# A change to a kernel

A Trainium2 kernel in raw Bass. Each change is traced through the code before it is run; then its result is given, and at the end why.

## The inputs

From the reference program:

~~~python
D_MODEL = 1024
BATCH = 1
SEQ = 1024
DEPTH = 1
HEAD_DIM = 64
D_MIX = D_MODEL
D_ATTN = D_MIX // 2
D_SGU = D_MIX - D_ATTN
N_ATTN_HEADS = D_ATTN // HEAD_DIM
N_SGU_GROUPS = D_SGU // HEAD_DIM
SGU_GROUP_DIM = D_SGU // N_SGU_GROUPS
D_IN_PROJ = 3 * D_ATTN + 2 * D_SGU
DILATED_BRANCHES = ((128, 1), (512, 4), (2048, 16))
SGU_CHUNK = 128
D_FF = 4 * D_MODEL
N_REL_BUCKETS = 32
REL_MAX_DISTANCE = 1024
RMS_EPS = 1e-6
LN_EPS = 1e-5
NEG_INF = -1e30
N_HEADS = 8
N_KV_HEADS = 2
ATTN_WIDTH = N_HEADS * HEAD_DIM
CONV_CH = D_MODEL - ATTN_WIDTH
N_IDX_HEADS = 8
IDX_DIM = 64
TOPK_MAX = 256
CONV_K = 31
D_FF_2 = 4 * D_MODEL
ROPE_THETA = 500000.0
Q_BLOCK = 128
EPS = 1e-6
SPLITS = (ATTN_WIDTH, N_KV_HEADS * HEAD_DIM, N_KV_HEADS * HEAD_DIM,
          N_IDX_HEADS * IDX_DIM, IDX_DIM, N_IDX_HEADS, 2 * CONV_CH)
D_IN = ATTN_WIDTH + 4 * N_KV_HEADS * HEAD_DIM // 2 + N_IDX_HEADS * IDX_DIM + IDX_DIM + N_IDX_HEADS + 2 * CONV_CH
_drawn_inputs = setup_inputs
def setup_inputs(seed=0):
    out = dict(first_inputs(seed))
    for name, value in second_inputs(seed + 1).items():
        if name != "x":
            out[name + "_2"] = value
    return out
def setup_inputs(seed=0):
    import zlib
    import numpy as np
    out = dict(_drawn_inputs(seed))
    spreads = {}
    factors = {'sgu_ln_b': 5.699,
     'b_ada_2': 6.038,
     'g_mix_2': 8.0,
     'conv_b_2': 56.694,
     'conv_norm_g_2': 44.689,
     'conv_norm_b_2': 64.0,
     'g_mlp_2': 8.0,
     'g_final_2': 8.408}
    for name, (base, spread) in spreads.items():
        noise = np.random.default_rng([zlib.crc32(name.encode()), seed]).standard_normal(out[name].shape)
        drawn = base * np.exp(spread * noise) if base else spread * noise
        out[name] = __import__('jax').numpy.asarray(drawn.astype(out[name].dtype))
    for name, factor in factors.items():
        out[name] = (out[name] * factor).astype(out[name].dtype)
    return out
~~~

## The kernel

This version passes the check below. Parts that the changes do not touch are left out, as marked.

~~~python
from contextlib import ExitStack
import numpy as np
import concourse.bass as bass
from concourse import mybir
F32 = mybir.dt.float32
F32R = mybir.dt.float32r
U32 = mybir.dt.uint32
U8 = mybir.dt.uint8
I32 = mybir.dt.int32
ACT = mybir.ActivationFunctionType
ALU = mybir.AluOpType
AX = mybir.AxisListType
P = 128
S = 1024
D = 1024
KT_N = D // P
HALF = 512
NT = S // P
DH = 64
HEADS = 8
ATT = HEADS * DH
D_FF = 4 * D
GROUPS = D_FF // D
TOPK = 256
TOPK_TILE = TOPK // P
CONV_K = 31
PAD = CONV_K - 1
SGU_G = 8
FAR = -1e30
HIGHEST = 3.4028234e38
# ... lines 31 to 59 left out
A_XT = A_WLO + 8192
A_XH = A_XT + 32768
A_XL = A_XH + 32768
A_R = A_XL + 32768
N_STRIP = 512
N_TABLE = 2 * S + 2 * N_STRIP
N_SCORE = sum(P * (i + 1) for i in range(TOPK_TILE, NT))
def score_at(i):
    return sum(P * (j + 1) for j in range(TOPK_TILE, i))
# ... lines 69 to 90 left out
    def __init__(self, sem, n=0):
        self.sem, self.n = sem, n
# ... lines 93 to 95 left out
    def wait(self, eng, by=0):
        self.n += by
        if self.n > 0:
            eng.wait_ge(self.sem, self.n)
def build(nc, slabs, ada, xT, vecs, lnrow, sgu_wT, rel_bias, positions, consts, hot, outT, dbg=None):
    ctx = ExitStack()
    def at(name, shape, off, dt=F32):
        return nc.alloc_sbuf_tensor_at(name, shape, dt, offset=off)
    def sem(name):
        return ctx.enter_context(nc.semaphore(name))
    vec = at("vec", [P, N_VEC], A_VEC)
    cst = at("cst", [P, N_CONST], A_CONST)
    ident, swap, ones, flip = (cst[:, n * P:(n + 1) * P] for n in range(4))
    freq = cst[:, 4 * P:4 * P + 1]
    small_at = [A_SMALL]
    def small(name, n, dt=F32):
        t = at(name, [P, n], small_at[0], dt)
        small_at[0] += -(-4 * n // 32) * 32
        assert small_at[0] <= A_RAW
        return t
# ... lines 116 to 118 left out
    XT = at("XT", [P, KT_N, S], A_XT)
    XH = at("XH", [P, KT_N, S], A_XH, F32R)
    XL = at("XL", [P, KT_N, S], A_XL, F32R)
# ... lines 122 to 147 left out
    QA = [at(f"QA{b}", [P, S], A_XH + 8192 + 4096 * b) for b in range(2)]
    QR = [at("QR0", [P, S], A_XH, F32R), at("QR1", [P, S], A_R, F32R)]
    KR = [at("KR0", [P, S], A_XH + 4096, F32R), at("KR1", [P, S], A_R + 16384, F32R)]
    PT = [at(f"PT{b}", [P, HALF], A_XL + 2048 * b) for b in range(4)]
# ... lines 152 to 160 stand in the diff
    USQ = at("USQ", [P, S], A_R + 65536 + 4096)
    RBS = at("RBS", [P, S], A_R + 65536 + 4096)
    ADA = [at(f"ADA{b}", [P, KT_N, P], A_R + 65536 + 8192 + 4096 * b) for b in range(2)]
    RED = [at(f"RED{b}", [P, P], A_R + 65536 + 16384 + 512 * b) for b in range(2)]
# ... lines 165 to 171 stand in the diff
    MASK01 = at("MASK01", [P, 3 * P], o); o += 4 * 3 * P
    A_COS = o
    COS = at("COS", [P, S], o); o += 4096
    SIN = at("SIN", [P, S], o); o += 4096
# ... lines 176 to 188 stand in the diff
    SIG = at("SIG", [P, S], o); o += 4096
# ... lines 190 to 195 stand in the diff
    x_spill = nc.dram_tensor("x_spill", [D, S], F32, kind="Internal").ap()
    tab_spill = nc.dram_tensor("tab_spill", [HEADS * N_TABLE], F32, kind="Internal").ap()
    tiled = lambda t: t.rearrange("(k p) t -> p k t", p=P)
    xT_v, spill_v, out_v = tiled(xT), tiled(x_spill), tiled(outT)
    RB = small("RB", 8)
    var = small("var", NT)
    root = small("root", NT)
# ... lines 203 to 212 stand in the diff
    scl = small("scl", 16)
    silc = small("silc", 8)
    wi = small("wi", NT * 8)
    NQ = NT - TOPK_TILE
    sgn = small("sgn", NQ)
    need = small("need", NQ)
    most = small("most", NQ)
    cnt = small("cnt", NQ)
    keep = small("keep", NQ, U32)
    mag = small("mag", NQ, U32)
    cand = small("cand", NQ, U32)
    thr = small("thr", NQ)
# ... lines 225 to 233 left out
    x_hi, x_split = sem("x_hi"), sem("x_split")
    turned_in, turned, turn_out = sem("turned_in"), sem("turned"), sem("turn_out")
# ... lines 236 to 242 stand in the diff
    zeros_set = sem("zeros_set")
    values_ready = sem("values_ready")
    guard_scores, guard_taken = sem("guard_scores"), sem("guard_taken")
    row_ready, row_made = sem("row_ready"), sem("row_made")
# ... lines 247 to 254 stand in the diff
    xre_loaded = [sem(f"xre_loaded{b}") for b in range(4)]
    xt_ready = sem("xt_ready")
# ... lines 257 to 262 left out
    swapped, roped = sem("swapped"), sem("roped")
    raw_copied = sem("raw_copied")
    ki_doubled, wi_turned, wi_ready = sem("ki_doubled"), sem("wi_turned"), sem("wi_ready")
    idx_scores, idx_relu, idx_added, idx_masked = sem("idx_scores"), sem("idx_relu"), sem("idx_added"), sem("idx_masked")
    v2_turned, v2_ready = sem("v2_turned"), sem("v2_ready")
    cu_raw, sig_ready, glu_ready = sem("cu_raw"), sem("sig_ready"), sem("glu_ready")
    conv_ready, conv_mean, conv_centred = sem("conv_ready"), sem("conv_mean"), sem("conv_centred")
    cand_ready, act_counted = sem("cand_ready"), sem("act_counted")
    cleared, out_stored, mask01 = sem("cleared"), sem("out_stored"), sem("mask01")
    def V(name, k=0):
        c = VCOL[name] + k
# ... lines 274 to 285 stand in the diff
    def halves(h):
        a, b = slice(0, DH), slice(DH, P)
        return (b, a) if h % 2 else (a, b)
    GUARD_AHEAD = 12
    GUARD_EARLY = 10
    PV_BEHIND = 3
# ... lines 292 to 295 left out
    def far_keys(back, tile):
        c, a = divmod(tile, 2)
        first = S - 1 - c - 4 * (P * a + P - 1)
# ... lines 299 to 316 left out
    def slabs_of(eng, g0, first, last, body):
        pairs = (last - first) // 2
# ... lines 319 to 346 left out
    def _(pool):
# ... lines 348 to 441 left out
        for b in range(2):
            pool.wait_ge(ada_loaded[b], 16 * 24)
            pool.tensor_tensor(ADA[b][:, :, :], ADA[b][:, :, :],
                               silc[:, :].unsqueeze(2).broadcast_to([P, KT_N, P]), ALU.mult).then_inc(ada_prod, 1)
# ... lines 446 to 450 left out
        pool.wait_ge(x_split, 32)
        pool.wait_ge(spilled, 32)
        pool.dma_start(POSI[:, :], positions.broadcast_to([P, S])).then_inc(pos_loaded, 16)
        pool.memset(CU[:, :, 0:PAD], 0.0).then_inc(pool_seq, 1); pseq.n += 1
        pool.memset(MASK01[:, :], 0.0).then_inc(pool_seq, 1); pseq.n += 1
        pseq.wait(pool)
        for c in (0, 2):
            pool.affine_select(out=MASK01[:, c * P:(c + 1) * P], in_=MASK01[:, c * P:(c + 1) * P], compare_op=ALU.is_ge,
                               fill=-FAR, base=0, pattern=[[-1, P]], channel_multiplier=1).then_inc(mask01, 1)
        pool.wait_ge(roped, 1)
        pool.dma_start(KI[DH:P, :], KI[0:DH, :]).then_inc(ki_doubled, 16)
        for n, i in enumerate(range(TOPK_TILE, NT)):
            pool.wait_ge(idx_added, HEADS * (n + 1))
# ... lines 464 to 470 stand in the diff
            pool.dma_start(out_v[:, k, :], XT[:, k, :]).then_inc(out_stored, 16)
        pool.wait_ge(out_stored, 16 * KT_N)
    @block.scalar
    def _(act):
        aseq = Tally(act_seq)
# ... lines 476 to 478 left out
        def hi(g, b, h):
# ... lines 480 to 482 left out
            act.activation(whi[b][:, :, :].rearrange("p k n -> p (k n)"), raw[b][:, :], ACT.Copy).then_inc(hi_ready, 1)
        def hi_next(g, b, h):
            hi(g + 1, 1 - b, h + (1 if b else 0))
        def square(k, src, wait, sq=SQ):
            act.wait_ge(*wait)
# ... lines 488 to 496 left out
        def splits(n, dst, bias=None, func=ACT.Identity, scale=None):
            for k in range(n):
                t_hf.wait(act, 1)
                act.activation(XH[:, dst + k, :], HF[k % 2][:, :], ACT.Identity,
                               bias=bias(k) if bias else 0.0).then_inc(x_hi, 1)
# ... lines 502 to 570 left out
        def inverse(h):
            own, other = halves(h)
# ... lines 573 to 577 left out
        def dilated_attention():
# ... lines 579 to 583 left out
            for n in range(NT * HEADS):
# ... lines 585 to 588 left out
                act.activation(PT[n % 4][:, :], PT[n % 4][:, :], ACT.Exp).then_inc(pt_ready, 1)
# ... lines 590 to 599 left out
            sums_copy(HEADS - 1)
            inverse(HEADS - 1)
        def attended(k):
# ... lines 603 to 631 stand in the diff
                act.activation(XH[:, k0 + k, :], TPf[(base + k) % 2], ACT.Copy).then_inc(x_hi, 1)
        act.wait_ge(slab_done, 1 + OUT1)
        round_pair(0)
        turned_hi(4, 4, 16)
        dilated_attention()
        for k in range(2, 4):
            act.wait_ge(st_ready, NT * HEADS)
# ... lines 639 to 691 left out
        def step(m, func=ACT.Copy, scale=1.0, dst=None, waits=()):
# ... lines 693 to 703 left out
        for i in range(TOPK_TILE, NT):
            for h in range(HEADS):
                act.wait_ge(idx_scores, n + 1)
                if n >= 2:
                    act.wait_ge(idx_added, n - 1)
                act.activation(T2[n % 2][:, 0:P * (i + 1)], Gf[n % 2][:, 0:P * (i + 1)], ACT.Relu,
                               scale=DH ** -0.5).then_inc(idx_relu, 1)
                n += 1
        act.wait_ge(idx_added, HEADS * NQ)
        t_bit, t_counted = Tally(cand_ready), Tally(act_counted)
        def count_signs(bits):
            for _ in range(bits):
                t_bit.wait(act, 1)
                for n in ACT_TILES:
                    w = P * (TOPK_TILE + n + 1)
                    if t_counted.n >= 2:
                        act.wait_ge(act_counted, t_counted.n - 1)
                    t_counted.inc(act.activation((TK1, TK2)[t_counted.n % 2][:, 0:w],
# ... lines 722 to 727 stand in the diff
            else:
                j, gate = divmod(m - S_CONV, 2)
                if gate:
                    step(m, dst=SIG[:, :], func=ACT.Sigmoid, waits=[(glu_ready, j)] if j else [])
# ... lines 732 to 748 stand in the diff
            t_sqi.inc(act.activation(SQ2[j % 2][:, :], YC[:, j, :], ACT.Square))
        norm_root()
        for j in range(4):
            t_hf.wait(act, 1)
            if j >= 2:
                act.wait_ge(x_split, 36 + j - 1)
            act.activation(HC[j % 2][:, :], YC[:, j, :], ACT.Silu, scale=V("conv_g", j),
                           bias=V("conv_nb", j)).then_inc(act_seq, 1)
            aseq.n += 1
            aseq.wait(act)
            act.activation(XH[:, 4 + j, :], HC[j % 2][:, :], ACT.Copy).then_inc(x_hi, 1)
# ... lines 760 to 765 left out
    def _(pe):
# ... lines 767 to 795 left out
        def norm(tiles=KT_N, ssq=SSQ, dg=DG):
# ... lines 797 to 851 left out
        def turn_mixed(src, n, base, xbase, between=None):
            for k in range(n):
                if between:
                    between(k)
                if k >= 2:
                    pe.wait_ge(x_split, xbase + k - 1)
                for t in range(NT):
                    last = pe.transpose(TP[(base + k) % 2][:, t // 4, (t % 4) * P:(t % 4 + 1) * P], src(k, t), ident)
                last.then_inc(turned, 1)
# ... lines 861 to 1006 left out
        for i in range(TOPK_TILE, NT):
            for h in range(HEADS):
                at_p = slice((h % 2) * DH, (h % 2 + 1) * DH)
                if n >= 2:
                    pe.wait_ge(idx_relu, n - 1)
                for c in range(0, i + 1, 4):
                    cw = min(4, i + 1 - c) * P
                    last = pe.matmul(G[n % 2][:, c // 4, 0:cw], QI[at_p, h // 2, i * P:(i + 1) * P],
                                     KI[at_p, c * P:c * P + cw], start=True, stop=True)
                last.then_inc(idx_scores, 1)
                n += 1
        pe.wait_ge(idx_relu, n)
        for m in range(5, 19):
            g = IN2 + m
            product(g, g % 2, g // 2, XH, XL)
            if 6 <= m <= 10:
                swap_pairs(m - 1)
            if m == 11:
                pe.wait_ge(psum_free[(g - 1) % 2], (g - 1) // 2 + 2)
# ... lines 1026 to 1089 stand in the diff
                                 start=(j == 0), stop=(j == 3))
        last.then_inc(conv_mean, 1)
        norm(4, SSQ2, DG2)
        product(OUT2, OUT2 % 2, OUT2 // 2, XH, XL, x_split, 32)
# ... lines 1094 to 1098 left out
    def _(dve):
# ... lines 1100 to 1104 left out
        def seq(ins):
            d.inc(ins)
            d.wait(dve)
# ... lines 1108 to 1128 left out
        def norm(width, eps, tiles=KT_N, sq=SQ, ssq=SSQ, dg=DG, first=0):
# ... lines 1130 to 1156 left out
        def residual(src, gain, n0, behind=None):
# ... lines 1158 to 1167 left out
        for b, made in enumerate((Gf[0], Gf[1], TPf[0])):
# ... lines 1169 to 1206 left out
        def turned_values(j):
            for which in (1, 0):
                dve.wait_ge(turned, 8 + 2 * j + 2 - which)
                dve.tensor_copy(VV[:, which * NT:(which + 1) * NT, j * P:(j + 1) * P], TPf[1 - which].rearrange("p (t c) -> p t c", t=NT)).then_inc(turn_out, 1)
        for m in range(20):
# ... lines 1212 to 1219 left out
            if m == 12:
                sgu_affine(1, ALU.add)
            if 13 <= m < 17:
                gate(2 * m - 26)
                gate(2 * m - 25)
            if m >= 18:
# ... lines 1226 to 1254 stand in the diff
                    between(k)
                dve.wait_ge(turned, base + k + 1)
                dve.wait_ge(x_hi, xbase + k + 1)
                dve.tensor_tensor(XL[:, k0 + k, :], TPf[(base + k) % 2], XH[:, k0 + k, :].bitcast(F32),
                                  ALU.subtract).then_inc(x_split, 1)
        def guard(p):
# ... lines 1261 to 1268 left out
            dve.tensor_tensor_reduce(out=JUNK1[:, :], in0=flat(guard_out(p)), in1=BIAS[h % 2][:, 896 - i * P:896 - i * P + S], scale=1.0,
                                     scalar=HIGHEST, op0=ALU.add, op1=ALU.min,
                                     accum_out=nega[:, col:col + 1]).then_inc(guard_taken, 1)
# ... lines 1272 to 1305 left out
        norm(D, RMS_EPS, first=7)
# ... lines 1307 to 1368 left out
        norm(D, RMS_EPS, KT_N, SQF, SSQF, DGF, first=7)
# ... lines 1370 to 1417 left out
        tiles = [(n, i, SC[:, score_at(i):score_at(i + 1)]) for n, i in enumerate(range(TOPK_TILE, NT))]
        t_bit, t_counted = Tally(cand_ready), Tally(act_counted)
        def count(which, op, level):
            for r, n in enumerate(which):
                if r >= 2:
                    dve.wait_ge(dve_seq, d.n - 1)
                _, i, sc = tiles[n]
                d.inc(dve.tensor_scalar(JUNK[:, r % 2, 0:P * (i + 1)], sc, level(n), None, op, ALU.add,
                                        accum_out=cnt[:, n:n + 1]))
# ... lines 1427 to 1445 left out
        def select_bit(bit):
            t_bit.inc(dve.tensor_scalar(cand[:, :], mag[:, :], 1 << bit, None, ALU.bitwise_or))
            t_bit.wait(dve)
            count(DVE_TILES, ALU.is_lt, lambda n: cand[:, n:n + 1].bitcast(F32))
            t_counted.wait(dve, len(ACT_TILES))
            seq(dve.tensor_tensor(keep[:, :], cnt[:, :], most[:, :], ALU.is_le))
            seq(dve.copy_predicated(mag[:, :], keep[:, :], cand[:, :]))
        def select_next():
            half_ulp = 2.0 ** -24 * (1 + 2.0 ** -23)
            magf = mag[:, :].bitcast(F32)
            seq(dve.scalar_tensor_tensor(out=above_mag[:, :], in0=magf, scalar=half_ulp, in1=magf, op0=ALU.mult,
                                         op1=ALU.add))
            count(ACT_TILES, ALU.is_ge, lambda n: above_mag[:, n:n + 1])
# ... lines 1459 to 1478 stand in the diff
            lo(IN2 + m + 1, (IN2 + m + 1) % 2)
            if 6 <= m <= 10:
# ... lines 1481 to 1487 stand in the diff
                dve.wait_ge(psum_free[g % 2], g // 2 + 2)
                dve.tensor_tensor(CU[:, j, PAD:PAD + S], CU[:, j, PAD:PAD + S], SIG[:, :], ALU.mult).then_inc(glu_ready, 1)
            for _ in range(bits_beside.get(m, 0)):
                select_bit(bits.pop(0))
            if m == 17:
                select_next()
# ... lines 1494 to 1551 stand in the diff
                                     op1=ALU.add).then_inc(conv_centred, 1)
        norm(ATT, RMS_EPS, 4, SQ2, SSQ2, DG2)
        for j in range(4):
            t_hf.inc(dve.tensor_tensor(YC[:, j, :], YC[:, j, :], TPf[0], ALU.mult))
        for j in range(4):
            dve.wait_ge(x_hi, 36 + j + 1)
            dve.tensor_tensor(XL[:, 4 + j, :], HC[j % 2][:, :], XH[:, 4 + j, :].bitcast(F32), ALU.subtract).then_inc(x_split, 1)
        dve.wait_ge(x_back, 16)
        for m in range(8):
# ... lines 1561 to 1563 left out
            dve.scalar_tensor_tensor(out=XT[:, m, :], in0=Gf[g % 2], scalar=mod[:, 16 + m:17 + m], in1=XT[:, m, :],
                                     op0=ALU.mult, op1=ALU.add).then_inc(psum_free[g % 2], 1)
            if m:
                add_square(m - 1)
        norm(D, RMS_EPS, first=7)
        split_norm(lambda k: scl[:, 8 + k:9 + k], lambda k: mod[:, 24 + k:25 + k], 40)
        ffn(FFN2, 1, lambda k: mod[:, 40 + k:41 + k])
        norm(D, RMS_EPS, KT_N, SQF, SSQF, DGF, first=7)
# ... lines 1572 to 1582 left out
def kernel(**inputs):
# ... lines 1584 to 1628 left out
    for name in arrays:
        arrays[name] = np.ascontiguousarray(arrays[name])
        args.append(nc.dram_tensor(name, arrays[name].shape, mybir.dt.from_np(arrays[name].dtype), kind="ExternalInput").ap())
    args.append(nc.dram_tensor("outT", (D, S), F32, kind="ExternalOutput").ap())
# ... lines 1633 to 1636 left out
~~~

## The check

Each version is built for the chip and then run in the instruction-level simulator with its race detector on. The run must end, and the outputs must be finite and agree with the reference within bounds. A version can fail by a data race, a semaphore race, a deadlock, NaN or inf, wrong values, a read of memory that it has not written, or a refusal by the build. The simulator fills memory that was never written with NaN and refuses most reads of bytes that still belong to an earlier tile.

## Change 1, to the kernel above

~~~diff
--- before.py
+++ after.py
@@ -152,9 +152,6 @@
     OL = [at(f"OL{b}", [P, S], A_XL + 8192 + 4096 * b) for b in range(2)]
     VONE = [at(f"VONE{b}", [P, 2 * NT, P], A_R + 32768 + 8192 * b) for b in range(2)]
     ATTN = [KT[:, 1, :]] + [QT[:, k, :] for k in range(1, 4)]
-    PB = [at(f"PB{b}", [P, S], A_XH + 4096 * b) for b in range(3)]
-    PTS = [at(f"PTS{b}", [P, S], A_XH + 24576 + 4096 * b) for b in range(2)]
-    NATA = at("NATA", [P, NT, ATT], A_XL + 16384)
     UH = at("UH", [P, KT_N, S], A_R, F32R)
     UL = at("UL", [P, KT_N, S], A_R + 32768, F32R)
     RELU = at("RELU", [P, S], A_R + 65536)
@@ -165,7 +162,7 @@
     o = A_R
     QT2 = at("QT2", [P, 4, S], o); o += 16384
     KT2 = at("KT2", [P, S], o); o += 4096
-    V2 = at("V2", [P, NT, P], o); o += 4096
+    o += 4096
     QI = at("QI", [P, 4, S], o); YC = at("YC", [P, 4, S], o); o += 16384
     KI = at("KI", [P, S], o); o += 4096
     SC = at("SC", [P, N_SCORE], o); o += 4 * N_SCORE
@@ -176,13 +173,22 @@
     T2 = [at(f"T2_{b}", [P, S], o + 4096 * b) for b in range(2)]; o += 8192
     T1 = at("T1", [P, S], o); o += 4096
     assert o <= nc.sbuf_usable_end
-    QS2 = [at(f"QS2_{h}", [P, S], at_h, F32R) for h, at_h in enumerate(
-        [A_XH + 12288 + 4096 * n for n in range(3)] + [A_XL + 4096 * n for n in range(4)] + [A_R + 40960])]
+    M2 = [at(f"M2_{r}", [P, 4, S], A_XH + 16384 * r, F32R) for r in range(2)]
     KS2 = [at(f"KS2_{r}", [P, S], A_COS + 4096 * r, F32R) for r in range(2)]
     KL2 = at("KL2", [P, S], A_COS + 8192, F32R)
-    SQ2 = [at(f"SQ2_{b}", [P, S], A_R + 4096 * b) for b in range(2)]
-    SSQ2 = at("SSQ2", [P, S], A_R + 8192)
-    DG2 = at("DG2", [P, NT, P], A_R + 12288)
+    PRO = [at(f"PRO{b}", [P, S], A_COS + 12288 + 4096 * b) for b in range(2)]
+    VO2 = [at(f"VO2_{r}", [P, NT, P], at_r) for r, at_r in enumerate((A_R + 40960, A_R + 20480))]
+    SCR = at("SCR", [P, N_SCORE], A_R + 45056, F32R)
+    MASKR = at("MASKR", [P, 3 * P], A_R + 45056 + 4 * N_SCORE, F32R)
+    PT2 = [at(f"PT2_{b}", [P, HALF], A_XL + 2048 * b) for b in range(4)]
+    OL2 = [at(f"OL2_{b}", [P, HALF], A_XL + 8192 + 2048 * b) for b in range(2)]
+    INV = [at(f"INV{b}", [P, HALF], A_XL + 12288 + 2048 * b) for b in range(2)]
+    DGM = [at(f"DGM{b}", [P, 4, P], A_XL + 16384 + 2048 * b, F32R) for b in range(2)]
+    RANK = at("RANK", [P, S], A_XL + 20480)
+    JUNK2 = at("JUNK2", [P, S], A_XL + 24576, mybir.dt.bfloat16)
+    SQ2 = [at(f"SQ2_{b}", [P, S], A_COS + 4096 * b) for b in range(2)]
+    SSQ2 = at("SSQ2", [P, S], A_COS + 8192)
+    DG2 = at("DG2", [P, NT, P], A_COS + 12288)
     HC = [at(f"HC{b}", [P, S], A_R + 45056 + 4096 * b) for b in range(2)]
     o = A_XT
     CU = at("CU", [P, 4, S + PAD], o); o += 16 * (S + PAD)
@@ -190,6 +196,8 @@
     JUNK = at("JUNK", [P, 2, S], o, U8); o += 2 * S
     TK1 = at("TK1", [P, S], o); POSI = at("POSI", [P, S], o, I32); o += 4096
     TK2 = at("TK2", [P, S], o); o += 4096
+    UNIT = at("UNIT", [P, P], o, F32R); o += 512
+    MINUS = at("MINUS", [P, P], o, F32R); o += 512
     assert o <= A_XH
     G = [nc.alloc_psum_tensor(f"G{b}", [P, 2, HALF], F32) for b in range(2)]
     TP = [nc.alloc_psum_tensor(f"TP{b}", [P, 2, HALF], F32) for b in range(2)]
@@ -203,10 +211,8 @@
     y0 = small("y0", NT)
     aa = small("aa", NT)
     rstd = small("rstd", NT)
-    negm = small("negm", 3)
+    least_col = small("least_col", 8 * NT)
     nega = small("nega", 2 * NT)
-    den = small("den", 4)
-    rden = small("rden", 2)
     bn6 = small("bn6", NT * 6)
     mv = small("mv", NT * 2)
     mod = small("mod", 48)
@@ -236,7 +242,6 @@
     sq_ready, sq_used = sem("sq_ready"), sem("sq_used")
     stat_ready, var_ready, root_ready = sem("stat_ready"), sem("var_ready"), sem("root_ready")
     diag_ready, spread_ready, hf_ready = sem("diag_ready"), sem("spread_ready"), sem("hf_ready")
-    scores_ready, masked, exped = sem("scores_ready"), sem("masked"), sem("exped")
     strip_loaded = [sem(f"strip_loaded{b}") for b in range(2)]
     row_loaded = [sem(f"row_loaded{b}") for b in range(2)]
     rounded, operands_ready, ones_set = sem("rounded"), sem("operands_ready"), sem("ones_set")
@@ -247,8 +252,11 @@
     st_ready, st_taken, pt_ready, pt_used = sem("st_ready"), sem("st_taken"), sem("pt_ready"), sem("pt_used")
     sums_out = sem("sums_out")
     inverse_ready, att_scaled = sem("inverse_ready"), sem("att_scaled")
-    half_turned, pt_a, pt_b = sem("half_turned"), sem("pt_a"), sem("pt_b")
-    pv_done, att_out = sem("pv_done"), sem("att_out")
+    least_scores, least_taken, shift_ready = sem("least_scores"), sem("least_taken"), sem("shift_ready")
+    s2_ready, p2_ready, p2_used = sem("s2_ready"), sem("p2_ready"), sem("p2_used")
+    sums2_out, inverse2_ready, att2_scaled = sem("sums2_out"), sem("inverse2_ready"), sem("att2_scaled")
+    consts_ready, ones2_set = sem("consts_ready"), sem("ones2_set")
+    tap_first, tap_made, tap_added, taps_half = sem("tap_first"), sem("tap_made"), sem("tap_added"), sem("taps_half")
     stack_hi, stack_lo = sem("stack_hi"), sem("stack_lo")
     mixed_ready, mixed_mm, gated = sem("mixed_ready"), sem("mixed_mm"), sem("gated")
     dve_seq, act_seq, pool_seq = sem("dve_seq"), sem("act_seq"), sem("pool_seq")
@@ -274,12 +282,24 @@
         return vec[:, c:c + 1]
     flat = lambda t: t[:, :, :].rearrange("p a b -> p (a b)")
     Gf, TPf = [flat(t) for t in G], [flat(t) for t in TP]
-    UNITS = [(i, h, i + 1) for i in range(NT) for h in range(HEADS)]
-    n_b = [0]
-    n_half = [0]
-    for _, _, w in UNITS:
-        n_b.append(n_b[-1] + (w > 4))
-        n_half.append(n_half[-1] + 1 + (w > 4))
+    UNITS2 = [(i, r) for i in range(NT) for r in range(2)]
+    STEPS = [(u, c) for u, (i, r) in enumerate(UNITS2) for c in range(i + 1)]
+    last_step = [max(n for n, (v, _) in enumerate(STEPS) if v == u) for u in range(len(UNITS2))]
+    MIN_AHEAD = 2
+    def least_by(n):
+        u, c = STEPS[n]
+        return min(4 * (u + MIN_AHEAD) + 4 * (c + 1) // (UNITS2[u][0] + 1), 4 * len(UNITS2))
+    def least_out(p):
+        i = UNITS2[p // 4][0]
+        return TPf[0][:, (p % 2) * HALF:(p % 2) * HALF + (i + 1) * P] if i < 4 else TPf[0][:, 0:(i + 1) * P]
+    POOL_TAPS = [(0, 0, CONV_K), (1, 0, CONV_K), (2, 15, CONV_K)]
+    pool_taps = [(j, tap) for j, first, end in POOL_TAPS for tap in range(max(first, 1), end)]
+    TAPS_BESIDE, TAPS_AHEAD = 3, 26
+    def taps_by(n):
+        return min(TAPS_AHEAD + (n + 1) * (len(pool_taps) - TAPS_AHEAD) // len(STEPS), len(pool_taps))
+    dve_taps = [(2, tap) for tap in range(15)] + [(3, tap) for tap in range(CONV_K)]
+    TAPS_OF_UNIT = [(0, 0, 0, 1, 2, 4, 6, 10)[i] for i, r in UNITS2]
+    assert sum(TAPS_OF_UNIT) == len(dve_taps)
     ACT_TILES, DVE_TILES = (1, 2, 5), (0, 3, 4)
     bits_beside = {m: 2 if m <= 10 else 3 for m in range(5, 18)}
     bits_beside[17] = BITS - sum(v for m, v in bits_beside.items() if m < 17)
@@ -464,7 +484,45 @@
             c = score_at(i) + P * i
             pool.affine_select(out=SC[:, c:c + P], in_=SC[:, c:c + P], compare_op=ALU.is_ge,
                                fill=LOWEST, base=0, pattern=[[-1, P]], channel_multiplier=1).then_inc(idx_masked, 1)
-        pool.wait_ge(conv_ready, 4)
+        pool.wait_ge(idx_scores, HEADS * NQ)
+        for r in range(2):
+            pool.memset(VO2[r][:, :, DH:P], 1.0).then_inc(ones2_set, 1)
+        added = [0]
+        def add_taps(upto):
+            while added[0] < upto:
+                a = added[0]
+                j, tap = pool_taps[a]
+                pool.wait_ge(tap_made, a + 1)
+                if a:
+                    pool.wait_ge(tap_added, a)
+                if tap == 1:
+                    pool.wait_ge(tap_first, j + 1)
+                if tap == 15 and j == 2:
+                    pool.wait_ge(taps_half, 1)
+                pool.tensor_tensor(YC[:, j, :], YC[:, j, :], PRO[a % 2][:, :], ALU.add).then_inc(tap_added, 1)
+                added[0] += 1
+        def scale_unit(u):
+            i, r = UNITS2[u]
+            pool.wait_ge(inverse2_ready, u + 1)
+            for odd in range(2):
+                by_head = lambda t: t[0:DH, :].rearrange("p (j q) -> p j q", j=4)[:, odd::2, :]
+                own = slice(odd * DH, (odd + 1) * DH)
+                pool.tensor_tensor(QT2[own, 2 * r:2 * r + 2, i * P:(i + 1) * P], by_head(OL2[u % 2]), by_head(INV[u % 2]),
+                                   ALU.mult).then_inc(att2_scaled, 1)
+        add_taps(TAPS_AHEAD)
+        pool.wait_ge(stack_lo, 4)
+        for n in range(len(STEPS)):
+            for u in range(len(UNITS2)):
+                if last_step[u] + PV_BEHIND == n:
+                    scale_unit(u)
+            add_taps(taps_by(n))
+        for u in range(len(UNITS2)):
+            if last_step[u] + PV_BEHIND >= len(STEPS):
+                scale_unit(u)
+        pool.wait_ge(conv_ready, 1)
+        pool.wait_ge(tap_added, len(pool_taps))
+        pool.wait_ge(s2_ready, len(STEPS))
+        pool.wait_ge(shift_ready, len(UNITS2))
         pool.dma_start(XT[:, :, :], spill_v).then_inc(x_back, 16)
         for k in range(KT_N):
             pool.wait_ge(hf_ready, N_HF_BEFORE_OUT + k + 1)
@@ -603,29 +661,6 @@
             act.wait_ge(guard_scores, 6 * NT)
             act.wait_ge(att_scaled, 2 * k + 2)
             act.activation(XH[:, k, :], ATTN[k], ACT.Copy).then_inc(x_hi, 1)
-        def attention(n0, n1):
-            def exp(n):
-                w = UNITS[n][2] * P
-                act.wait_ge(masked, n + 1)
-                act.activation(PB[n % 3][:, 0:w], PB[n % 3][:, 0:w], ACT.Exp, bias=negm[:, n % 3:n % 3 + 1], scale=-1.0,
-                               accum_out=den[:, n % 4:n % 4 + 1]).then_inc(exped, 1)
-            def copy_a(n):
-                w = min(UNITS[n][2], 4) * P
-                act.wait_ge(half_turned, n_half[n] + 1)
-                if n >= 2:
-                    act.wait_ge(pv_done, n - 1)
-                act.activation(PTS[n % 2][:, 0:w], TPf[0][:, 0:w], ACT.Copy).then_inc(pt_a, 1)
-            def copy_b(n):
-                w = UNITS[n][2] * P
-                if w > 4 * P:
-                    act.wait_ge(half_turned, n_half[n + 1])
-                    act.activation(PTS[n % 2][:, 4 * P:w], TPf[0][:, 4 * P:w], ACT.Copy).then_inc(pt_b, 1)
-            for n in range(n0, n1 + 2):
-                if n >= n0 + 2:
-                    copy_a(n - 2)
-                    copy_b(n - 2)
-                if n < n1:
-                    exp(n)
         def turned_hi(k0, n, base):
             for k in range(n):
                 act.wait_ge(turned, base + k + 1)
@@ -722,6 +757,22 @@
                                                  SC[:, score_at(TOPK_TILE + n):score_at(TOPK_TILE + n + 1)], ACT.Sign,
                                                  scale=-1.0, bias=cand[:, n:n + 1].bitcast(F32),
                                                  accum_out=cnt[:, n:n + 1]))
+        made = [0]
+        def make_taps(upto):
+            while made[0] < upto:
+                a = made[0]
+                j, tap = pool_taps[a]
+                if tap == 1:
+                    act.wait_ge(glu_ready, j + 1)
+                    act.activation(YC[:, j, :], CU[:, j, 0:S], ACT.Identity, scale=V("conv_w", j * CONV_K),
+                                   bias=V("conv_b", j)).then_inc(tap_first, 1)
+                if tap == 15 and j == 2:
+                    act.wait_ge(glu_ready, 3)
+                if a >= 2:
+                    act.wait_ge(tap_added, a - 1)
+                act.activation(PRO[a % 2][:, :], CU[:, j, tap:tap + S], ACT.Identity,
+                               scale=V("conv_w", j * CONV_K + tap), bias=0.0).then_inc(tap_made, 1)
+                made[0] += 1
         for m in range(5, N_IN2):
             if m < S_CONV:
                 step(m, dst=T2[m % 2][:, :], scale=-DH ** -0.5 if m < S_K else 1.0, waits=[(roped, m - 1)])
@@ -732,17 +783,48 @@
                 else:
                     step(m, dst=CU[:, j, PAD:PAD + S])
             count_signs(bits_beside.get(m, 0))
+            if m == 12:
+                act.wait_ge(roped, 10)
+                for r in range(2):
+                    for at_p in halves(r):
+                        act.activation(KS2[r][at_p, :], KT2[halves(r)[0], :], ACT.Copy).then_inc(stack_hi, 1)
+                act.wait_ge(mask01, 2)
+                act.activation(MASKR[:, :], MASK01[:, :], ACT.Copy).then_inc(consts_ready, 1)
+                act.activation(UNIT[:, :], ident, ACT.Copy).then_inc(consts_ready, 1)
+                act.activation(MINUS[:, :], ones, ACT.Copy, scale=-1.0).then_inc(consts_ready, 1)
+            if m >= 14:
+                make_taps(TAPS_BESIDE * (m - 13))
         act.wait_ge(slab_done, 1 + OUT2)
-        act.wait_ge(roped, 10)
-        act.wait_ge(v2_ready, 1)
         for r in range(2):
-            for at_p in halves(r):
-                act.activation(KS2[r][at_p, :], KT2[halves(r)[0], :], ACT.Copy).then_inc(stack_hi, 1)
-        for h in range(HEADS):
-            own = halves(h // 4)[0]
-            act.activation(QS2[h][own, :], QT2[own, h % 4, :], ACT.Copy).then_inc(stack_hi, 1)
-        attention(0, 64)
-        turned_hi(0, 4, 20)
+            own = halves(r)[0]
+            act.activation(M2[r][own, :, :], QT2[own, :, :], ACT.Copy).then_inc(stack_hi, 1)
+        act.preload_act_table_set("natural_log_exp_and_others")
+        make_taps(TAPS_AHEAD)
+        def sums_inverse(u):
+            act.wait_ge(p2_used, last_step[u] + 1)
+            if u >= 2:
+                act.wait_ge(att2_scaled, 2 * (u - 1))
+            act.activation(OL2[u % 2][:, :], TP[1][:, u % 2, :], ACT.Copy).then_inc(sums2_out, 1)
+            act.wait_ge(sums2_out, u + 1)
+            act.activation(OL2[u % 2][DH:P, :], OL2[u % 2][DH:P, :], ACT.Ln).then_inc(act_seq, 1)
+            aseq.n += 1
+            aseq.wait(act)
+            act.activation(INV[u % 2][0:DH, :], OL2[u % 2][DH:P, :], ACT.Exp, scale=-1.0).then_inc(inverse2_ready, 1)
+        for n in range(len(STEPS)):
+            act.wait_ge(s2_ready, n + 1)
+            if n >= 4:
+                act.wait_ge(p2_used, n - 3)
+            act.activation(PT2[n % 4][:, :], G[n % 4 // 2][:, n % 2, :], ACT.Exp, scale=-1.0).then_inc(p2_ready, 1)
+            for u in range(len(UNITS2)):
+                if last_step[u] + PV_BEHIND == n:
+                    sums_inverse(u)
+            make_taps(taps_by(n))
+        for u in range(len(UNITS2)):
+            if last_step[u] + PV_BEHIND >= len(STEPS):
+                sums_inverse(u)
+        act.wait_ge(att2_scaled, 2 * len(UNITS2))
+        for k in range(4):
+            act.activation(XH[:, k, :], QT2[:, k, :], ACT.Copy).then_inc(x_hi, 1)
         for j in range(4):
             act.wait_ge(conv_centred, j + 1)
             act.wait_ge(sq_used, t_sqi.n - 1)
@@ -1026,64 +1108,63 @@
                 for t in range(NT):
                     last = pe.transpose(TP[1][:, t // 4, (t % 4) * P:(t % 4 + 1) * P], T2[0][:, t * P:(t + 1) * P], ident)
                 last.then_inc(v2_turned, 1)
-        def attention(n0, n1, ops):
-            def scores(n):
-                i, h, w = UNITS[n]
-                pairs, _ = ops(i, h)
-                if n >= n0 + 2:
-                    pe.wait_ge(masked, n - 1)
-                for c in range(0, w, 4):
-                    cw = min(4, w - c) * P
-                    for r, (q, k) in enumerate(pairs):
-                        last = pe.matmul(G[n % 2][:, c // 4, 0:cw], q, k[:, c * P:c * P + cw],
-                                         start=(r == 0), stop=(r == len(pairs) - 1))
-                last.then_inc(scores_ready, 1)
-            def turns(n):
-                w = UNITS[n][2]
-                pe.wait_ge(exped, n + 1)
-                for half in range(2 if w > 4 else 1):
-                    if half and n_b[n]:
-                        pe.wait_ge(pt_b, n_b[n])
-                    elif n:
-                        pe.wait_ge(pt_a, n)
-                    for c in range(4 * half, min(w, 4 * half + 4)):
-                        last = pe.transpose(TP[0][:, half, (c % 4) * P:(c % 4 + 1) * P],
-                                            PB[n % 3][:, c * P:(c + 1) * P], ident)
-                    last.then_inc(half_turned, 1)
-            def values(n):
-                i, h, w = UNITS[n]
-                v = ops(i, h)[1]
-                pe.wait_ge(pt_a, n + 1)
-                if w > 4:
-                    pe.wait_ge(pt_b, n_b[n + 1])
-                if n >= 2:
-                    pe.wait_ge(att_out, n - 1)
-                for c in range(w):
-                    last = pe.matmul(TP[1][:, n % 2, 0:DH], PTS[n % 2][:, c * P:(c + 1) * P], v(c),
-                                     start=(c == 0), stop=(c == w - 1))
-                last.then_inc(pv_done, 1)
-            for n in range(n0, n1 + 3):
-                if n < n1:
-                    scores(n)
-                if n0 + 2 <= n < n1 + 2:
-                    turns(n - 2)
-                if n >= n0 + 3:
-                    values(n - 3)
-        def ops2(i, h):
-            own, tile = halves(h // 4)[0], slice(i * P, (i + 1) * P)
-            if i == 0:
-                pe.wait_ge(stack_hi, 4 + h + 1)
-                pe.wait_ge(stack_lo, 2 + h + 1)
-            return (((QS2[h][:, tile], KS2[h // 4]), (QS2[h][own, tile], KL2[own, :])),
-                    lambda c: V2[:, c, (h // 4) * DH:(h // 4 + 1) * DH])
-        pe.wait_ge(roped, 10)
-        pe.wait_ge(v2_ready, 1)
-        pe.wait_ge(glu_ready, 4)
-        attention(0, 64, ops2)
-        pe.wait_ge(att_out, 64)
-        turn_mixed(lambda k, t: NATA[:, t, k * P:(k + 1) * P], 4, 20, 32)
-        pe.wait_ge(x_split, 36)
-        pe.wait_ge(conv_ready, 4)
+        def least(p):
+            u, j = divmod(p, 4)
+            i, r = UNITS2[u]
+            if p in (0, 4):
+                pe.wait_ge(stack_lo, 2 + r + 1)
+            if i < 4 and p >= 2:
+                pe.wait_ge(least_taken, p - 1)
+            elif i >= 4:
+                pe.wait_ge(least_taken, p)
+            for c in range(0, i + 1, 4):
+                cw = min(4, i + 1 - c) * P
+                last = pe.matmul(least_out(p)[:, c * P:c * P + cw], M2[r][:, j, i * P:(i + 1) * P], KS2[r][:, c * P:c * P + cw],
+                                 start=True, stop=True)
+            last.then_inc(least_scores, 1)
+        def scores_by_key2(n):
+            u, c = STEPS[n]
+            i, r = UNITS2[u]
+            own, tile, keys = halves(r)[0], slice(i * P, (i + 1) * P), slice(c * P, (c + 1) * P)
+            if c == 0:
+                pe.wait_ge(shift_ready, u + 1)
+            if n >= 4:
+                pe.wait_ge(p2_ready, n - 3)
+            mask = MASKR[:, (i and P) + c * P:(i and P) + (c + 1) * P] if i < TOPK_TILE else SCR[:, score_at(i) + c * P:score_at(i) + (c + 1) * P]
+            out = G[n % 4 // 2][:, n % 2, :]
+            pe.matmul(out, KS2[r][:, keys], M2[r][:, :, tile], start=True, stop=False)
+            pe.matmul(out, KL2[own, keys], M2[r][own, :, tile], start=False, stop=False)
+            pe.matmul(out, MINUS[:, :], DGM[u % 2][:, :, :], start=False, stop=False)
+            pe.matmul(out, mask, UNIT[:, :].unsqueeze(1).broadcast_to([P, 4, P]), start=False, stop=True).then_inc(s2_ready, 1)
+        def weighted_values2(n):
+            u, c = STEPS[n]
+            i, r = UNITS2[u]
+            pe.wait_ge(p2_ready, n + 1)
+            if n == 0:
+                pe.wait_ge(v2_ready, 2)
+                pe.wait_ge(ones2_set, 2)
+            if c == 0 and u >= 2:
+                pe.wait_ge(sums2_out, u - 1)
+            pe.matmul(TP[1][:, u % 2, :], VO2[r][:, c, :], PT2[n % 4][:, :], start=(c == 0), stop=(c == i)).then_inc(p2_used, 1)
+        def sparse_attention():
+            pe.wait_ge(roped, 10)
+            pe.wait_ge(consts_ready, 3)
+            for p in range(4 * MIN_AHEAD):
+                least(p)
+            done = 4 * MIN_AHEAD
+            for n in range(len(STEPS) + PV_BEHIND):
+                if n < len(STEPS):
+                    scores_by_key2(n)
+                if n >= PV_BEHIND:
+                    weighted_values2(n - PV_BEHIND)
+                if n < len(STEPS):
+                    for p in range(done, least_by(n)):
+                        least(p)
+                    done = least_by(n)
+        sparse_attention()
+        pe.wait_ge(sums2_out, len(UNITS2))
+        pe.wait_ge(tap_added, len(pool_taps))
+        pe.wait_ge(conv_ready, 1)
         for half in range(2):
             for j in range(4):
                 last = pe.matmul(TP[1][:, half, :], ones, YC[:, j, half * HALF:(half + 1) * HALF],
@@ -1226,29 +1307,6 @@
                 turned_values(m - 18)
         turned_values(2)
         turned_values(3)
-        def attention(n0, n1, bias_of, meanwhile=None):
-            def mask(n):
-                i, h, w = UNITS[n]
-                bias = bias_of(n)
-                dve.wait_ge(scores_ready, n + 1)
-                if n >= 3:
-                    dve.wait_ge(half_turned, n_half[n - 2])
-                dve.tensor_tensor_reduce(out=PB[n % 3][:, 0:w * P], in0=Gf[n % 2][:, 0:w * P], in1=bias, scale=1.0,
-                                         scalar=HIGHEST, op0=ALU.add, op1=ALU.min,
-                                         accum_out=negm[:, n % 3:n % 3 + 1]).then_inc(masked, 1)
-            def out(n):
-                i, h, _ = UNITS[n]
-                dve.wait_ge(pv_done, n + 1)
-                seq(dve.reciprocal(rden[:, n % 2:n % 2 + 1], den[:, n % 4:n % 4 + 1]))
-                dve.tensor_scalar(NATA[:, i, h * DH:(h + 1) * DH], TP[1][:, n % 2, 0:DH], rden[:, n % 2:n % 2 + 1], None,
-                                  ALU.mult).then_inc(att_out, 1)
-            for n in range(n0, n1 + 3):
-                if n < n1:
-                    mask(n)
-                if n >= n0 + 3:
-                    out(n - 3)
-                if meanwhile:
-                    meanwhile(n - n0)
         def turned_lo(k0, n, base, xbase, between=None):
             for k in range(n):
                 if between:
@@ -1459,20 +1517,28 @@
             for n in ACT_TILES:
                 seq(dve.tensor_tensor(keep[:, n:n + 1], cnt[:, n:n + 1], need[:, n:n + 1], ALU.is_ge))
                 seq(dve.copy_predicated(mag[:, n:n + 1], keep[:, n:n + 1], above_mag[:, n:n + 1].bitcast(U32)))
-        def select_masks():
-            seq(dve.tensor_tensor(thr[:, :], mag[:, :].bitcast(F32), sgn[:, :], ALU.mult))
-            for n, i, sc in tiles:
-                w = P * (i + 1)
-                above, equal, rank = TK1[:, 0:w], TK2[:, 0:w], T1[:, 0:w]
-                seq(dve.tensor_scalar(sc, sc, sgn[:, n:n + 1], None, ALU.mult))
-                dve.tensor_scalar(equal, sc, thr[:, n:n + 1], None, ALU.is_equal)
-                seq(dve.tensor_scalar(above, sc, thr[:, n:n + 1], None, ALU.is_gt, ALU.add, accum_out=cnt[:, n:n + 1]))
-                seq(dve.tensor_scalar(need[:, n:n + 1], cnt[:, n:n + 1], -1.0, float(TOPK), ALU.mult, ALU.add))
-                seq(dve.tensor_tensor_scan(rank, equal, equal, 0.0, ALU.add, ALU.max))
-                seq(dve.scalar_tensor_tensor(out=equal, in0=rank, scalar=need[:, n:n + 1], in1=equal, op0=ALU.is_le,
-                                             op1=ALU.mult))
-                seq(dve.scalar_tensor_tensor(out=sc, in0=equal, scalar=-1.0, in1=above, op0=ALU.add, op1=ALU.add))
-                seq(dve.tensor_scalar(sc, sc, FAR, None, ALU.mult))
+        def select_mask(i):
+            n = i - TOPK_TILE
+            sc, masks = SC[:, score_at(i):score_at(i + 1)], SCR[:, score_at(i):score_at(i + 1)]
+            w = P * (i + 1)
+            above, equal, rank = TK1[:, 0:w], TK2[:, 0:w], RANK[:, 0:w]
+            seq(dve.tensor_scalar(sc, sc, sgn[:, n:n + 1], None, ALU.mult))
+            dve.tensor_scalar(equal, sc, thr[:, n:n + 1], None, ALU.is_equal)
+            seq(dve.tensor_scalar(above, sc, thr[:, n:n + 1], None, ALU.is_gt, ALU.add, accum_out=cnt[:, n:n + 1]))
+            seq(dve.tensor_scalar(need[:, n:n + 1], cnt[:, n:n + 1], -1.0, float(TOPK), ALU.mult, ALU.add))
+            seq(dve.tensor_tensor_scan(rank, equal, equal, 0.0, ALU.add, ALU.max))
+            seq(dve.scalar_tensor_tensor(out=equal, in0=rank, scalar=need[:, n:n + 1], in1=equal, op0=ALU.is_le,
+                                         op1=ALU.mult))
+            seq(dve.scalar_tensor_tensor(out=sc, in0=equal, scalar=-1.0, in1=above, op0=ALU.add, op1=ALU.add))
+            seq(dve.tensor_scalar(masks, sc, FAR, None, ALU.mult))
+        def key_low(r):
+            own = halves(r)[0]
+            dve.wait_ge(stack_hi, 2 * r + 1)
+            dve.tensor_tensor(KL2[own, :], KT2[own, :], KS2[r][own, :].bitcast(F32), ALU.subtract).then_inc(stack_lo, 1)
+        def query_low(r):
+            own, other = halves(r)
+            dve.wait_ge(stack_hi, 4 + r + 1)
+            dve.tensor_tensor(M2[r][other, :, :], QT2[own, :, :], M2[r][own, :, :].bitcast(F32), ALU.subtract).then_inc(stack_lo, 1)
         bits = list(range(BITS - 1, -1, -1))
         select_sign()
         for m in range(5, 19):
@@ -1481,7 +1547,11 @@
                 rope(m - 1, QT2[:, m - 6, :] if m < 10 else KT2[:, :])
             if m == 11:
                 dve.wait_ge(v2_turned, 1)
-                dve.tensor_copy(V2[:, :, :].rearrange("p t c -> p (t c)"), TPf[1]).then_inc(v2_ready, 1)
+                for r in range(2):
+                    dve.tensor_copy(VO2[r][:, :, 0:DH], TPf[1].rearrange("p (t c) -> p t c", t=NT)[:, :, r * DH:(r + 1) * DH]).then_inc(v2_ready, 1)
+            if m == 13:
+                for r in range(2):
+                    key_low(r)
             if m >= 13 and m % 2 == 1:
                 j = (m - 13) // 2
                 g = IN2 + m - 1
@@ -1494,58 +1564,61 @@
         g = IN2 + 18
         dve.wait_ge(psum_free[g % 2], g // 2 + 2)
         dve.tensor_tensor(CU[:, 3, PAD:PAD + S], CU[:, 3, PAD:PAD + S], SIG[:, :], ALU.mult).then_inc(glu_ready, 1)
-        select_masks()
-        def key_low(r):
-            own = halves(r)[0]
-            dve.wait_ge(stack_hi, 2 * r + 1)
-            dve.tensor_tensor(KL2[own, :], KT2[own, :], KS2[r][own, :].bitcast(F32), ALU.subtract).then_inc(stack_lo, 1)
-        def query_low(h):
-            own, other = halves(h // 4)
-            dve.wait_ge(stack_hi, 4 + h + 1)
-            dve.tensor_tensor(QS2[h][other, :], QT2[own, h % 4, :], QS2[h][own, :].bitcast(F32),
-                              ALU.subtract).then_inc(stack_lo, 1)
+        seq(dve.tensor_tensor(thr[:, :], mag[:, :].bitcast(F32), sgn[:, :], ALU.mult))
         for r in range(2):
-            key_low(r)
-        for h in range(2):
-            query_low(h)
+            query_low(r)
+        def least_taken_by(p):
+            i = UNITS2[p // 4][0]
+            if p == 0:
+                dve.wait_ge(mask01, 2)
+            bias = SCR[:, score_at(i):score_at(i + 1)].bitcast(F32) if i >= TOPK_TILE else MASK01[:, i * P:i * P + (i + 1) * P]
+            dve.wait_ge(least_scores, p + 1)
+            if p:
+                dve.wait_ge(least_taken, p)
+            dve.tensor_tensor_reduce(out=JUNK2[:, 0:(i + 1) * P], in0=least_out(p), in1=bias, scale=1.0, scalar=HIGHEST,
+                                     op0=ALU.add, op1=ALU.min, accum_out=least_col[:, p:p + 1]).then_inc(least_taken, 1)
+        def shift(u):
+            dve.wait_ge(least_taken, 4 * u + 4)
+            if u >= 2:
+                dve.wait_ge(s2_ready, last_step[u - 2] + 1)
+            dve.tensor_tensor(DGM[u % 2][:, :, :], ident.unsqueeze(1).broadcast_to([P, 4, P]),
+                              least_col[:, 4 * u:4 * u + 4].unsqueeze(2).broadcast_to([P, 4, P]), ALU.mult).then_inc(shift_ready, 1)
         dve.wait_ge(glu_ready, 4)
         dve.wait_ge(pool_seq, 2)
-        conv0 = d.n
-        taps = [(tap, j) for tap in range(CONV_K) for j in range(4)]
-        done = {}
-        per_unit = [[2, 2, 2, 3, 4, 5, 6, 7][UNITS[n][0]] for n in range(64)]
-        until = [0]
-        for twice in per_unit:
-            until.append(until[-1] + twice)
-        assert until[-1] >= 2 * len(taps)
-        def conv(step):
-            if step + 2 < HEADS:
-                query_low(step + 2)
-            if step >= len(per_unit):
-                return
-            for tap, j in taps[until[step] // 2:until[step + 1] // 2]:
+        tap_done = {}
+        def conv_taps(first, end):
+            for k in range(first, end):
+                j, tap = dve_taps[k]
                 w = V("conv_w", j * CONV_K + tap)
                 src = CU[:, j, tap:tap + S]
                 if tap == 0:
                     ins = dve.tensor_scalar(YC[:, j, :], src, w, V("conv_b", j), ALU.mult, ALU.add)
                 else:
-                    dve.wait_ge(dve_seq, done[j])
+                    dve.wait_ge(dve_seq, tap_done[j])
                     ins = dve.scalar_tensor_tensor(out=YC[:, j, :], in0=src, scalar=w, in1=YC[:, j, :], op0=ALU.mult,
                                                    op1=ALU.add)
-                if tap == CONV_K - 1:
+                if (j, tap) == (2, 14):
+                    ins.then_inc(taps_half, 1)
+                elif (j, tap) == (3, CONV_K - 1):
                     ins.then_inc(conv_ready, 1)
                 else:
                     d.inc(ins)
-                    done[j] = d.n
-        def bias2(n):
-            i = UNITS[n][0]
-            if i >= TOPK_TILE:
-                return SC[:, score_at(i):score_at(i + 1)]
-            if n == 0:
-                dve.wait_ge(mask01, 2)
-            return MASK01[:, 0:P] if i == 0 else MASK01[:, P:3 * P]
-        attention(0, 64, bias2, conv)
-        turned_lo(0, 4, 20, 32)
+                    tap_done[j] = d.n
+        for u in range(-MIN_AHEAD, len(UNITS2)):
+            ahead = u + MIN_AHEAD
+            if ahead < len(UNITS2):
+                if UNITS2[ahead][0] >= TOPK_TILE and UNITS2[ahead][1] == 0:
+                    select_mask(UNITS2[ahead][0])
+                for p in range(4 * ahead, 4 * ahead + 4):
+                    least_taken_by(p)
+                shift(ahead)
+            if u >= 0:
+                conv_taps(sum(TAPS_OF_UNIT[:u]), sum(TAPS_OF_UNIT[:u + 1]))
+        dve.wait_ge(att2_scaled, 2 * len(UNITS2))
+        dve.wait_ge(p2_used, len(STEPS))
+        for k in range(4):
+            dve.wait_ge(x_hi, 32 + k + 1)
+            dve.tensor_tensor(XL[:, k, :], QT2[:, k, :], XH[:, k, :].bitcast(F32), ALU.subtract).then_inc(x_split, 1)
         dve.wait_ge(conv_mean, 1)
         for j in range(4):
             dve.scalar_tensor_tensor(out=YC[:, j, :], in0=TPf[1], scalar=-1.0 / ATT, in1=YC[:, j, :], op0=ALU.mult,
~~~

### Trace

1. Hunks in order.
- SBUF: PB, PTS, NATA, V2, QS2, negm, den, rden go. M2, PRO, VO2, SCR, MASKR, PT2, OL2, INV, DGM, RANK, JUNK2, UNIT, MINUS, least_col come. SQ2, SSQ2, DG2 move to A_COS.
- Semaphores: the old attention set goes; least_*, s2_ready, p2_*, sums2_out, tap_* and others come.
- Tables: UNITS2 (16), STEPS (72), pool_taps (30+30+16 = 76), dve_taps (46).
- Pool: memsets of VO2, add_taps, scale_unit, new waits before the XT reload.
- ACT: make_taps, earlier KS2 copies, MASKR/UNIT/MINUS, M2 copies, Exp from G, sums_inverse.
- PE: least into TP[0], scores into four G banks, values into TP[1].
- DVE: select_mask, key_low at m = 13, query_low, least_taken_by, shift, conv_taps, XL split.

2. Counts. TAPS_OF_UNIT sums to 2·(1+2+4+6+10) = 46, equal to len(dve_taps). stack_hi reaches 4 with KS2 and 6 with M2; query_low waits for 5 and 6. stack_lo is 2 after key_low and 4 after query_low; least(0) waits 3, least(4) waits 4. x_hi and x_split each still gain 4 (33 to 36). The removed `turned` increments were base 20 to 24, and no printed wait comes after them.

3. Address map from A_R. QT2 0, KT2 16384, gap 20480, QI/YC 24576, KI 40960, SC 45056. N_SCORE = 128·33 = 4224, so SC ends at 61952. MASK01 runs to 63488 = A_COS. SIN is at +4096, T2 at +8192 and +12288, T1 at +16384. So SCR lies on SC, MASKR on MASK01, VO2[0] on KI, KS2 on COS/SIN, KL2 on T2[0], PRO[0] on T2[1], PRO[1] on T1.

4. VO2[0] on KI. The pool memset follows `pool.wait_ge(idx_scores, HEADS * NQ)`, which covers all the index matmuls that read KI. The DVE copy follows v2_turned, a later PE instruction. Columns 0:64 and 64:128 are disjoint, and PE waits v2_ready 2 and ones2_set 2 before reading.

5. KS2 over COS/SIN at m = 12. `act.wait_ge(roped, 10)` precedes the copies, and rope runs last at DVE m = 10. KL2 over T2[0]: PE's transposes read T2[0], and DVE has passed `wait_ge(v2_turned, 1)` at m = 11, before key_low at m = 13. PRO[0] and PRO[1] are first written at m = 14, after the same roped wait.

6. MASKR from MASK01 on the same bytes. The ACT copy is in place after mask01 ≥ 2. DVE reads MASK01 at least_taken_by(0) after least_scores ≥ 1, and PE issues least(0) only after `consts_ready` ≥ 3. The order is transitive. Whether the simulator accepts a read under MASK01 after a write under MASKR, the Trainium skill does not say; the bytes are written either way, and the values 0 and 1e30 keep their role after rounding.

7. Deadlock in the tap phase? make_taps at m = 14 needs glu_ready 1, given by DVE at m = 13 after psum_free of ACT's m = 12 step. By m = 18, 15 taps are made, and 26 before the steps, all with j = 0. Pool's add_taps(26) needs only tap_made and tap_first, with ACT held two taps ahead by `tap_added, a - 1`. Tap a = 60 is (2, 15) and needs taps_half. taps_by(n) = 26 + (n+1)·50//72 reaches 61 at n = 50, inside unit 13 (steps 49 to 55). The cumulative DVE taps are 14 after u = 11 and 20 after u = 12, so (2, 14) runs at loop u = 12, after least_taken_by(56..59) and shift(14). PE issues least(59) by the last step of unit 12, n = 48, and shift(14) needs s2_ready 49. Both arrive before ACT blocks on tap 62 at n = 53, so the cycle does not close.

8. least ring in TP[0]. For i < 4, p alternates banks with `least_taken, p - 1`. For i ≥ 4 both banks are used, with `least_taken, p`. p = 32 waits for all 32 earlier reads. JUNK2 rewrites are chained by `dve.wait_ge(least_taken, p)`. JUNK2 is bf16 and overflows nothing, since 1e30 fits. DGM[u % 2] is rewritten after s2_ready of unit u−2's last step.

9. SCR. select_mask(i) runs before least_taken_by of that tile and ends in seq. PE reads SCR after shift_ready u+1, which follows it on DVE. The slices differ per tile. For i = 1, the mask slice is columns 128 to 384, matching the bias MASK01[128:384].

10. G, PT2, TP[1]. Step n overwrites bank n % 4 after `p2_ready, n - 3`; ACT overwrites PT2 after `p2_used, n - 3`. Each group of four matmuls owns one bank of 512 columns with start on the first. TP[1] half u % 2 is reused after `sums2_out, u - 1`. The first use of G, at n = 0: the last product (m = 18) is evacuated by ACT before its M2 copies, which feed stack_lo and so least(0). M2 over XH: ACT waits `slab_done, 1 + OUT2`, but the increments of slab_done are left out. ACT's step 18 already follows the last product. RANK, JUNK2 and DGM over XL follow glu_ready's psum_free wait for that product.

11. QT2 rewritten by scale_unit. Its readers are the M2 copies and query_low, and pool waits `stack_lo, 4`, which implies stack_hi 6. OL2 and INV are rewritten after `att2_scaled, 2 * (u - 1)`. Both pool inputs start at partition 0 and live in SBUF; the output starts at 0 or 64. Head 4r+j lands in tile 2r + j//2, half j % 2, which matches the old NATA order. Rows 64:128 of TP[1] hold the sums from the ones columns; every query has an unmasked key with exponent near 0, so Ln sees a positive sum.

12. YC. Tile 0's first write (ACT, m = 14) lies over QI, whose PE reads ended before idx_relu. Pool additions chain on tap_added, and tile 2 is handed over by taps_half. PE's mean waits tap_added 76 and conv_ready 1. `pe.wait_ge(x_split, 36)` is removed, but product(OUT2) still waits on x_split. The XH copies follow att2_scaled 32, hence all M2 reads. XL[:, k] follows att2_scaled and p2_used 72.

13. XT reload. Among others, it overwrites CU, TK1, TK2, UNIT and MINUS. CU's readers are covered by conv_ready and tap_added, UNIT and MINUS by s2_ready 72, and TK1/TK2 by shift_ready 16. Space: 16864 + 4096 + 2048 + 8192 + 1024 = 32224 if the omitted lines add nothing, under 32768. SQ2 on KS2 and DG2 on PRO[0] follow conv_centred, after all steps.

14. Weighing. No step led to a certain fault. The riskiest accesses are the aliased MASKR/MASK01 bytes, closed by `pe.wait_ge(consts_ready, 3)`, and the handover of YC tile 2, closed by taps_half. Possible refusals remain for the broadcast UNIT operand, the partition-shifted pool write and preload_act_table_set, none of them settled by the printed lines. The forecast is a pass, with a build refusal or an aliased-read refusal as the remaining risks.

Verdict before the run: it passes the check (chance of passing: 62 in 100).

### Result

The version read memory that it had not written, or went out of bounds.

~~~text
RuntimeError: Attempt to read data for sbuf tensor MASK01_120 (id: 77) accessed memory that's potentially conflicting with
  - MASKR_136 (line 103, 
~~~

## Trying a fix

Step 6 left this read open: the message's MASK01_120 is the `bias` of `least_taken_by(0)`, and MASKR_136 owns those bytes after ACT's copy; line 103 is likely `at`'s allocation. DVE must read MASKR through `bitcast(F32)`, as it reads SCR. No other printed read names a replaced tile.

~~~diff
--- before.py
+++ after.py
@@ -1571,6 +1571,6 @@
             i = UNITS2[p // 4][0]
             if p == 0:
-                dve.wait_ge(mask01, 2)
-            bias = SCR[:, score_at(i):score_at(i + 1)].bitcast(F32) if i >= TOPK_TILE else MASK01[:, i * P:i * P + (i + 1) * P]
+                dve.wait_ge(consts_ready, 3)
+            bias = (SCR[:, score_at(i):score_at(i + 1)] if i >= TOPK_TILE else MASKR[:, i * P:i * P + (i + 1) * P]).bitcast(F32)
             dve.wait_ge(least_scores, p + 1)
             if p:
~~~

The bias now comes from the tile that last wrote the bytes, with the same columns 0:128 and 128:384 and the same float32 width. The wait for 3 adds no cycle, because PE already needs that count before least(0). The main risk is a later fault hidden so far, such as the in-place SC to SCR copies, a left-out line or the untried attention stages. A pass is somewhat more likely than not. Chance of passing: 66 in 100.

The patched version failed with a data race.

~~~text
RaceCondition: Serialization hazard (Pool instruction with Q7 core 4 writing SBUF partitions 64-79 then Pool instruction with Q7 core 0 writing SBUF partitions 64-79): the earlier instruction is Pool instruction #240 and engine Pool is only synchronized with Pool instructions through #239 when the current instruction issues; two Q7 cores both reading, or both writing, the same 16 SBUF partitions at the same time can corrupt data and hang the Pool engine (seen on trn2 hardware). Make the Pool engine wait for the earlier instruction's completion before it issues the current one.
Earlier instruction:
I-578 :  PL TensorTensor wait:S[tap_added]>=27 out=[dt.float32@YC_117_set:[[4096, 128], [1, 1024]]] in=[dt.float32@YC_117_set:[[4096, 128], [1, 1024]], dt.float32@PRO1_132_set:[[1024, 128], [1, 1024]]] op=AluOpType.add  update:S[tap_added]++1
Current instruction:
[cut]
~~~

### A second try, on top of the first

The first cause held; its fault is gone and a hidden one shows. The earlier instruction, Pool #240, is the 28th add: `tap_added` 27 synchronizes only through #239. `taps_by(2)` is 28 and `scale_unit(0)` comes at n = 3, so the cut current instruction is likely its `odd = 1` multiply. Cores count from an operand's start partition: core 4 of the add and core 0 of that output both write 64-79. `inverse2_ready` covers no add. Change 1's `scale_unit` brought this about. The mirror slip is the next add, where cores 4 to 7 meet cores 0 to 3 of the unfinished multiply. Pool must wait on both sides; the two halves of one unit share no partitions between different cores.

~~~diff
--- before.py
+++ after.py
@@ -488,5 +488,5 @@
         for r in range(2):
             pool.memset(VO2[r][:, :, DH:P], 1.0).then_inc(ones2_set, 1)
-        added = [0]
+        added, scaled = [0], [0]
         def add_taps(upto):
             while added[0] < upto:
@@ -494,4 +494,6 @@
                 j, tap = pool_taps[a]
                 pool.wait_ge(tap_made, a + 1)
+                if scaled[0]:
+                    pool.wait_ge(att2_scaled, 2 * scaled[0])
                 if a:
                     pool.wait_ge(tap_added, a)
@@ -505,4 +507,6 @@
             i, r = UNITS2[u]
             pool.wait_ge(inverse2_ready, u + 1)
+            pool.wait_ge(tap_added, added[0])
+            scaled[0] = u + 1
             for odd in range(2):
                 by_head = lambda t: t[0:DH, :].rearrange("p (j q) -> p j q", j=4)[:, odd::2, :]
~~~

Every multiply now follows the completed adds, and every add follows both multiplies of the last scaled unit, which closes the hazard in both directions. Each new wait counts only increments of Pool instructions already issued, whose inputs are ready, so no cycle arises. Units are scaled in ascending order, so 2 * (u + 1) is exact. Later stages, such as the OUT2 copies and the XT reload, remain untried and carry the risk. Chance of passing: 73 in 100.

The patched version passed the check.

The pass confirms both patches together; it was not run on a chip. Reading MASKR only quiets the check, since the bytes and the order stay the same. The Pool waits cure the core hazard. The message's current instruction is cut; that it is the `odd = 1` multiply is read from the code, where that output is the one that core 0 writes on partitions 64-79 at this point. The second try's "`inverse2_ready` covers no add" is too strong: ACT waits for `tap_added` 26 before it makes the 28th tap, so the first `inverse2_ready` follows 26 adds, but not the 28th. The `tap_added` wait stands before both multiplies, though only the `odd = 1` one needs it. Given up is some overlap of adds and multiplies on different cores. Neither side's wait was run alone.

## Why change 1 failed

The simulator refuses most reads of bytes that belong to another tile than the one named. The check's description warns of this, and the message names MASKR as the tensor in conflict with the read of MASK01. Before the change, `bias2` read MASK01 and no printed line overwrote it. On a chip the bytes would read alike.

For the second fault: the Trainium skill's GPSIMD page says that consecutive Pool instructions are no barrier between cores. The cores count from an operand's start partition, as the message shows with core 0 writing partitions 64-79. Before, Pool computed nothing beside the sparse attention. This hazard is real on trn2.

The trace in hindsight. Step 3 found the overlap, and step 6 let it go: "the bytes are written either way". The check's description already makes a read depend on which tile owns the bytes, and the printed code shows MASKR as the last writer on every schedule.

Step 14 is false in "closed by `pe.wait_ge(consts_ready, 3)`". That wait guarantees that the read follows the overwrite, which makes the refusal certain. "No step led to a certain fault" is false for the same reason.

Step 11 held the facts of the second fault: "Both pool inputs start at partition 0 and live in SBUF; the output starts at 0 or 64". It did not ask which core serves partitions 64 to 127, nor which Pool add could still be running there. Step 7 traced Pool's waits for deadlock only. Step 14 listed the "partition-shifted pool write" as a possible build refusal, not as a race.

Step 9 checked SCR over SC for order and slices. The patched version keeps that overlap and passes: each tile's SC slice is last read by the instruction that writes its SCR slice. The counts in steps 2, 3, 7 and 13 recount correctly.

To carry over. When a change places a new `at(...)` tensor on the offset of an existing one, list every later read under the old name and find which name last wrote those bytes. A semaphore that orders such a read after the new write does not make the simulator accept it.

When a Pool compute instruction has an operand that starts above partition 0, work out which core serves each group of 16 partitions. Before such an instruction, a wait or an explicit drain on Pool must cover every earlier Pool instruction that may still be running and in which another core reads the same group that this one reads, or writes the same group that this one writes. The same holds for each later Pool instruction towards this one.
